# A change to a kernel

A Trainium2 kernel in raw Bass. Each change is traced through the code before it is run; then its result is given, and at the end why.

## The inputs

From the reference program:

~~~python
D_MODEL = 1024
BATCH = 1
SEQ = 1024
DEPTH = 1
MEM_LEN = 256
HEAD_DIM = 64
EPS = 1e-6
N_LRU_HEADS = 6
D_LRU = N_LRU_HEADS * HEAD_DIM
CONV_WIDTH = 4
LRU_C = 8.0
N_SWA_HEADS = 6
N_SWA_KV = 2
SWA_GROUP = N_SWA_HEADS // N_SWA_KV
D_SWA = N_SWA_HEADS * HEAD_DIM
D_SWA_KV = N_SWA_KV * HEAD_DIM
WINDOW = 128
BLOCK = 128
N_MEM_HEADS = 4
D_MEM = N_MEM_HEADS * HEAD_DIM
D_MIX = D_LRU + D_SWA + D_MEM
D_IN = 2 * D_LRU + D_SWA + 2 * D_SWA_KV + D_MEM
N_EXPERTS = 32
TOP_K = 4
D_FF = D_MODEL
SWIGLU_ALPHA = 1.702
SWIGLU_LIMIT = 7.0
MOE_BLOCK = 128
kernel_name = "hymba_style_rglru_swa_sink_mem_moe"
_drawn_inputs = setup_inputs
def setup_inputs(seed: int = 0) -> dict:
    key = jax.random.key(seed)
    ks = jax.random.split(key, 32)
    f32 = jnp.float32
    L = DEPTH
    def nrm(k, shape, scale):
        return jax.random.normal(k, shape, f32) * scale
    def gain(k, shape):
        return 1.0 + 0.05 * jax.random.normal(k, shape, f32)
    u = jax.random.uniform(ks[8], (L, D_LRU), f32, 0.9, 0.999)
    a0 = u ** (1.0 / LRU_C)
    lam = jnp.log(a0) - jnp.log1p(-a0)
    return {
        "x": jax.random.normal(ks[0], (BATCH, SEQ, D_MODEL), f32),
        "mem": jax.random.normal(ks[1], (BATCH, MEM_LEN, D_MODEL), f32),
        "g_mix": gain(ks[2], (L, D_MODEL)),
        "w_in": nrm(ks[3], (L, D_MODEL, D_IN), D_MODEL ** -0.5),
        "conv_w": nrm(ks[4], (L, CONV_WIDTH, D_LRU), CONV_WIDTH ** -0.5),
        "conv_b": nrm(ks[5], (L, D_LRU), 0.02),
        "lru_wa": nrm(ks[6], (L, N_LRU_HEADS, HEAD_DIM, HEAD_DIM), HEAD_DIM ** -0.5),
        "lru_ba": nrm(ks[7], (L, D_LRU), 0.02),
        "lru_wx": nrm(ks[9], (L, N_LRU_HEADS, HEAD_DIM, HEAD_DIM), HEAD_DIM ** -0.5),
        "lru_bx": nrm(ks[10], (L, D_LRU), 0.02),
        "lru_lambda": lam,
        "q_norm_swa": gain(ks[11], (L, HEAD_DIM)),
        "k_norm_swa": gain(ks[12], (L, HEAD_DIM)),
        "swa_sinks": nrm(ks[13], (L, N_SWA_HEADS), 0.5),
        "g_mem": gain(ks[14], (L, D_MODEL)),
        "w_mem_kv": nrm(ks[15], (L, D_MODEL, 2 * D_MEM), D_MODEL ** -0.5),
        "q_norm_mem": gain(ks[16], (L, HEAD_DIM)),
        "k_norm_mem": gain(ks[17], (L, HEAD_DIM)),
        "g_out_lru": gain(ks[18], (L, D_LRU)),
        "g_out_swa": gain(ks[19], (L, D_SWA)),
        "g_out_mem": gain(ks[20], (L, D_MEM)),
        "w_out": nrm(ks[21], (L, D_MIX, D_MODEL), D_MIX ** -0.5),
        "g_ffn": gain(ks[22], (L, D_MODEL)),
        "w_router": nrm(ks[23], (L, D_MODEL, N_EXPERTS), D_MODEL ** -0.5),
        "b_router": nrm(ks[24], (L, N_EXPERTS), 0.01),
        "w1": nrm(ks[25], (L, N_EXPERTS, D_MODEL, 2 * D_FF), D_MODEL ** -0.5),
        "b1": nrm(ks[26], (L, N_EXPERTS, 2 * D_FF), 0.02),
        "w2": nrm(ks[27], (L, N_EXPERTS, D_FF, D_MODEL), D_FF ** -0.5),
        "b2": nrm(ks[28], (L, N_EXPERTS, D_MODEL), 0.02),
    }
def setup_inputs(seed=0):
    import zlib
    import numpy as np
    out = dict(_drawn_inputs(seed))
    spreads = {}
    factors = {'lru_ba': 6.807, 'lru_bx': 3.945, 'swa_sinks': 6.046, 'b1': 6.773, 'b2': 7.801}
    for name, (base, spread) in spreads.items():
        noise = np.random.default_rng([zlib.crc32(name.encode()), seed]).standard_normal(out[name].shape)
        drawn = base * np.exp(spread * noise) if base else spread * noise
        out[name] = __import__('jax').numpy.asarray(drawn.astype(out[name].dtype))
    for name, factor in factors.items():
        out[name] = (out[name] * factor).astype(out[name].dtype)
    return out
~~~

## The kernel

This version passes the check below. Parts that the changes do not touch are left out, as marked.

~~~python
from contextlib import ExitStack
import concourse.bass as bass
from concourse import mybir
F32 = mybir.dt.float32
F32R = mybir.dt.float32r
F16 = mybir.dt.float16
BF16 = mybir.dt.bfloat16
I32 = mybir.dt.int32
U32 = mybir.dt.uint32
ALU = mybir.AluOpType
ACT = mybir.ActivationFunctionType
AX_X = mybir.AxisListType.X
P = 128
D = 1024
S = 1024
NT = S // P
KD = D // P
MEM = 256
DH = 64
# ... lines 20 to 23 left out
E = 32
TOPK = 4
FF = 1024
HALF = 512
EPS = 1e-6
LIMIT = 7.0
ALPHA = 1.702
PASS = 2 * P
MAXPART = S // PASS
NPASS = 50
XW = D + E
SLOT = 2048
NSLOT = 12
# ... lines 37 to 43 stand in the diff
C_GMIX, C_GMEM, C_CONVW, C_CONVB, C_BA, C_BX, C_LAM, C_QS, C_KS, C_QM, C_KM, C_GOL, C_GOS, C_GOM = (
    0, 8, 16, 28, 31, 34, 37, 40, 41, 42, 43, 44, 47, 50)
NCOL = 52
# ... lines 47 to 50 left out
def hymba_layer(nc, x, mem, g_mix, w_in, conv_w, conv_b, lru_wa, lru_ba, lru_wx, lru_bx, lru_lambda,
# ... lines 52 to 54 left out
    with ExitStack() as ctx:
        def sb(name, shape, dt=F32):
            return ctx.enter_context(nc.sbuf_tensor(name, shape, dt))
        def sem(name):
# ... lines 59 to 62 left out
        ident = sb("ident", [P, P])
# ... lines 64 to 77 left out
        TE, TPART, TTWO, TDBL, TALL = 0, P, 2 * P, 3 * P, 4 * P
# ... lines 79 to 82 left out
        idx_cur = sb("idx_cur", [P, 2], I32)
        no_index = sb("no_index", [P, 2], I32)
        pad = sb("pad", [P, 2])
        gate_cur = sb("gate_cur", [P, 2])
# ... lines 87 to 91 left out
        xh = sb_early("xh", [P, NT, D])
# ... lines 93 to 131 left out
        xrT = [uT[:, 9 + i, :].rearrange("p (k t) -> p k t", k=KD) for i in range(2)]
        lg, ex, mask, tmpe = (sqtmp[:, 1, i * NT * E:(i + 1) * NT * E].rearrange("p (t e) -> p t e", t=NT)
                              for i in range(4))
        gates, posm = (a[:, :, :].rearrange("p a b -> p (a b)")[:, 0:NT * E].rearrange("p (t e) -> p t e", t=NT)
                       for a in (km, vm))
        gatesT, b2_sb = uT[:, 11, :], uT[:, 12, :]
        b1_raw = uT[0:2 * E, 0:2, :].rearrange("p a b -> p (a b)")
        early.close()
        w_hi = [sb(f"w_hi{i}", [P, 4, HALF], F32R) for i in range(SPLIT)]
        w_lo = [sb(f"w_lo{i}", [P, 4, HALF], F32R) for i in range(SPLIT)]
# ... lines 142 to 157 stand in the diff
        x_in = [sem(f"x_in{i}") for i in range(2)]
        wA_in = [sem(f"wA_in{i}") for i in range(2)]
        wB_in = [sem(f"wB_in{i}") for i in range(3)]
        xrow_out = [sem(f"xrow_out{i}") for i in range(2)]
        gates_out, init_out = sem("gates_out"), sem("init_out")
        pool_const = sem("pool_const")
        dve_const = sem("dve_const")
        pool_step, dve_step = sem("pool_step"), sem("dve_step")
        sq_sum = sem("sq_sum")
        ms_ready = sem("ms_ready")
        rt_ready = sem("rt_ready")
        scaled = sem("scaled")
        tr_done, tr_out = sem("tr_done"), sem("tr_out")
        mkv_done, mkv_out = sem("mkv_done"), sem("mkv_out")
        in_done, in_out = sem("in_done"), sem("in_out")
        conv_done = sem("conv_done")
        gate_mm, gate_act = sem("gate_mm"), sem("gate_act")
        ab_ready, frac_ready, root_ready = sem("ab_ready"), sem("frac_ready"), sem("root_ready")
        gelu_done, ylru, lru_sq, lru_ss = sem("gelu_done"), sem("ylru"), sem("lru_sq"), sem("lru_ss")
        nsq, nss, nroot, normed = sem("nsq"), sem("nss"), sem("nroot"), sem("normed")
        sc_done, sc_out, nmx_ready, exp_done, sink_in, sink_exp = map(
            sem, "sc_done sc_out nmx_ready exp_done sink_in sink_exp".split())
        pt_done, pt_act, pt_dve, pv_done, o_ready, o_ss, yt_done, yt_out = map(
            sem, "pt_done pt_act pt_dve pv_done o_ready o_ss yt_done yt_out".split())
        grp_ms, grp_root, grp_rs = sem("grp_ms"), sem("grp_root"), sem("grp_rs")
        op_done, op_out, h_sq, h_ms, h_root, xr_ready = map(
            sem, "op_done op_out h_sq h_ms h_root xr_ready".split())
        xt_done, xt_out, lg_done, lg_out = map(sem, "xt_done xt_out lg_done lg_out".split())
        ex_in, ex_done, mask_ready, pos_done, gates_ready, gt_done, gt_out, init_mm, init_ready = map(
            sem, "ex_in ex_done mask_ready pos_done gates_ready gt_done gt_out init_mm init_ready".split())
        ptab_ready, ttab_ps, ttab_ready = sem("ptab_ready"), sem("ttab_ps"), sem("ttab_ready")
        slot_in = [sem(f"slot_in{i}") for i in range(RAW)]
# ... lines 190 to 203 stand in the diff
        zeroed, moe_step = sem("zeroed"), sem("moe_step")
        units = [(h, c) for h in range(2) for c in range(6)]
        units += [(h, c) for c in (K, V) for h in range(2)] + [(h, c) for c in (Q, Q + 1, Q + 2, QM, QM + 1) for h in range(2)]
        upos = {u: i for i, u in enumerate(units)}
        normt = [(uT[:, K, :], S, C_KS), (km[:, :, :].rearrange("p a b -> p (a b)"), 2 * MEM, C_KM)]
        normt += [(uT[:, Q + i, :], S, C_QS) for i in range(3)] + [(uT[:, QM + i, :], S, C_QM) for i in range(2)]
        norm_units = [(h, n) for h in range(2) for n, (_, w, _) in enumerate(normt) if h < w // HALF]
# ... lines 211 to 217 left out
            scb.append(scb[-1] + len(score_banks(kind)))
            hc.append(hc[-1] + heads(kind))
            ytc.append(ytc[-1] + heads(kind) // 2)
# ... lines 221 to 236 stand in the diff
            (C_GMIX, g_mix, KD), (C_GMEM, g_mem, KD), (C_CONVB, conv_b, LT), (C_BA, lru_ba, LT), (C_BX, lru_bx, LT),
            (C_LAM, lru_lambda, LT), (C_GOL, g_out_lru, LT), (C_GOS, g_out_swa, LT), (C_GOM, g_out_mem, 2))]
        vector_rows += [(C_CONVW, 12, 0, P, conv_w[0].rearrange("w (k p) -> (w k) p", p=P))]
# ... lines 240 to 247 left out
        def _(sp):
# ... lines 249 to 269 left out
            def load_slot(e, s):
# ... lines 271 to 275 left out
                sp.dma_start(dst, src.rearrange("o p k c -> (o p) k c")).then_inc(slot_in[s % RAW], 16)
            sp.wait_ge(ylru, 2 * LT)
            sp.dma_start(gbc, g_ffn.to_broadcast([P, D])).then_inc(gbc_in, 16)
# ... lines 279 to 286 left out
            for half in range(2):
                sp.dma_start(b1_raw[half * E:(half + 1) * E, :], b1[0]).then_inc(b1_in, 16)
# ... lines 289 to 296 left out
            with sp.Fori(0, total) as p:
                e_now = sp.value_load(ttab[0:1, bass.ds(p + TE, 1)], min_val=0, max_val=E - 1)
                e_next = sp.value_load(ttab[0:1, bass.ds(p + (TE + 1), 1)], min_val=0, max_val=E - 1)
                for s in range(RAW, RAW + NSLOT):
                    sp.wait_ge(raw_done[s % RAW], p * (NSLOT // RAW) + s // RAW)
                    load_slot(e_now if s < NSLOT else e_next, s % NSLOT)
        @block.gpsimd
        def _(po):
            po.memset(ident[:, :], 0.0).then_inc(pool_step, 1)
# ... lines 306 to 334 left out
            po.dma_start(b_rt[:, :], b_router.to_broadcast([P, E])).then_inc(rt_in, 16)
            po.dma_start(sinkb[:, :], swa_sinks.to_broadcast([P, NQ])).then_inc(rt_in, 16)
# ... lines 337 to 357 left out
            for i in range(NT):
                po.wait_ge(xr_ready, i + 1)
                po.dma_start(xrows[i * P:(i + 1) * P, 0:D], xrow[i % 2]).then_inc(xrow_out[i % 2], 16)
# ... lines 361 to 363 left out
            po.wait_ge(xt_done, 2 * NT)
            po.memset(gatesT, 0.0).then_inc(padded, 1)
            po.memset(b2_sb, 0.0).then_inc(padded, 1)
# ... lines 367 to 372 stand in the diff
            none_reg, last_row = po.alloc_register("none"), po.alloc_register("last_row")
            po.reg_mov(none_reg, 0)
            def by_index(idx, g):
                return bass.IndirectOffsetOnAxis(ap=idx[:, g:g + 1], axis=0)
            def gather_x():
                po.wait_ge(zeroed, 2)
                for g in range(2):
                    po.reg_add(last_row, none_reg, S - 1)
                    po.indirect_dma_start(out=xg[:, g, :], out_offset=None, in_=xrows[:, :],
                                          in_offset=by_index(idx_next, g),
                                          bounds_check=last_row, oob_is_err=False).then_inc(xg_in, 16)
# ... lines 384 to 392 stand in the diff
                dbl = po.value_load(ttab[0:1, bass.ds(p + TDBL, 1)], min_val=0, max_val=NPASS)
                before = (p, dbl)
                def body(groups):
                    po.tensor_tensor(idx_cur[:, :], idx_next[:, :], no_index[:, :], ALU.add).then_inc(idxcur_ready, 1)
                    po.wait_ge(idx_ready, p + 2)
                    for g in groups:
                        po.wait_ge(xgt_done[g], before[g] + 1)
                    po.wait_ge(gate_copied, p + 1)
# ... lines 401 to 416 stand in the diff
                    body((0, 1))
                with po.Else():
                    body((0,))
            po.wait_ge(xg_in, total * 32 + 32)
        @block.scalar
        def _(act_e):
# ... lines 423 to 443 left out
            for u in range(4):
                act_e.wait_ge(mkv_done, u + 1)
                dst = km[:, u, :] if u < 2 else vm[:, u - 2, :]
                act_e.activation(dst, ps[:, u, 0:MEM], ACT.Copy).then_inc(mkv_out, 1)
            def take_unit(i):
# ... lines 449 to 452 left out
                act_e.activation(uT[:, c, h * HALF:(h + 1) * HALF], ps[:, i % 4, :], ACT.Copy).then_inc(in_out, 1)
            def lru_gates(c):
# ... lines 455 to 462 left out
                act_e.activation(lru_tmp[:, 3, :], lru_tmp[:, 1, :], ACT.Tanh, scale=col(C_SP8 + c)).then_inc(ab_ready, 1)
                act_e.activation(lru_tmp[:, 4, :], lru_tmp[:, 1, :], ACT.Exp, scale=col(C_NSP8 + c)).then_inc(ab_ready, 1)
# ... lines 465 to 485 left out
            for h in range(2):
                act_e.wait_ge(nss, len(normt))
                act_e.activation(rroot[0:NH, h * HALF:(h + 1) * HALF], ps[0:NH, 4 + h, :],
                                 ACT.Sqrt, bias=col(C_EPS)[0:NH], scale=1.0 / DH).then_inc(nroot, 1)
# ... lines 490 to 502 left out
            def take_probs(j):
                kind, b = items[j]
                for k in range(0, heads(kind) // 2, 2):
# ... lines 506 to 508 left out
                    act_e.activation(probsT[:, 4 * k:4 * k + 4, :], ps[:, 4, :].rearrange("p (a b) -> p a b", a=4),
                                     ACT.Copy).then_inc(pt_act, 1)
# ... lines 511 to 529 left out
            for i in range(NT):
# ... lines 531 to 536 left out
                for m in range(2):
                    act_e.wait_ge(xt_done, 2 * i + m + 1)
                    if i >= 2:
                        act_e.wait_ge(lg_done, i - 1)
                    act_e.activation(xrT[i % 2][:, 4 * m:4 * m + 4, :],
                                     ps[:, 6, :].rearrange("p (a b) -> p a b", a=4), ACT.Copy).then_inc(xt_out, 1)
            act_e.wait_ge(ex_in, 1)
            act_e.activation(ex[:, :, :], ex[:, :, :], ACT.Exp).then_inc(ex_done, 1)
            for i in range(2):
                act_e.wait_ge(gt_done, 4 * i + 4)
                act_e.wait_ge(padded, 2)
# ... lines 548 to 555 stand in the diff
            act_e.wait_ge(w_used, SPLIT)
            act_e.preload_act_table(ACT.Gelu_apprx_sigmoid)
            for s in range(LEAD):
                act_e.wait_ge(slot_in[s], 16)
# ... lines 560 to 566 stand in the diff
            total = act_e.value_load(ttab[0:1, TALL:TALL + 1], min_val=1, max_val=NPASS)
            with act_e.Fori(0, total) as p:
                two = act_e.value_load(ttab[0:1, bass.ds(p + TTWO, 1)], min_val=0, max_val=1)
                dbl = act_e.value_load(ttab[0:1, bass.ds(p + TDBL, 1)], min_val=0, max_val=NPASS)
                p12 = act_e.snap(p * NSLOT)
# ... lines 572 to 590 stand in the diff
                            act_e.wait_ge(at_done[g], pieces[g] + (j + 1))
# ... lines 592 to 612 stand in the diff
                    body((0,))
        @block.tensor
        def _(pe):
            pe.wait_ge(pool_const, 1)
            pe.wait_ge(vec_in, 16 * NVEC)
            pe.transpose(ps[:, 0, 0:NCOL], vrow[:, :], ident[0:NCOL, 0:NCOL]).then_inc(vec_ps, 1)
# ... lines 619 to 703 left out
            for u, (h, n) in enumerate(norm_units):
# ... lines 705 to 707 left out
                pe.matmul(ps[:, 4 + u % 4, :], headrow[:, 2 * n:2 * n + 2, :].rearrange("p a b -> p (a b)"),
                          rroot[:, h * HALF:(h + 1) * HALF], start=True, stop=True).then_inc(spread, 1)
# ... lines 710 to 727 left out
            def transpose_probs(j):
                kind, b = items[j]
                for k in range(heads(kind) // 2):
# ... lines 731 to 736 left out
                    for a in range(4):
                        h, part = 2 * k + a // 2, a % 2
# ... lines 739 to 787 left out
            def project(i):
                kk = 0
# ... lines 790 to 799 left out
            def route(i):
# ... lines 801 to 813 left out
                m.then_inc(lg_done, 1)
# ... lines 815 to 819 left out
            def token_ids(n, bank):
                pe.wait_ge(onehot_ready, n)
# ... lines 822 to 840 left out
            for i in range(NT):
                pe.transpose(ps[0:E, i // 4, (i % 4) * P:(i % 4 + 1) * P], gates[:, i, :], ident[:, :]).then_inc(gt_done, 1)
# ... lines 843 to 857 left out
            def three(acc, hi, lo, whi, wlo, first, last):
                pe.matmul(acc, hi, whi, start=first, stop=False)
                pe.matmul(acc, hi, wlo, start=False, stop=False)
                return pe.matmul(acc, lo, whi, start=False, stop=last)
            pe.wait_ge(idx_ready, 1)
            pe.wait_ge(xg_in, 32)
            transpose_x(0, 4)
            total = pe.value_load(ttab[0:1, TALL:TALL + 1], min_val=1, max_val=NPASS)
            with pe.Fori(0, total) as p:
                two = pe.value_load(ttab[0:1, bass.ds(p + TTWO, 1)], min_val=0, max_val=1)
                dbl = pe.value_load(ttab[0:1, bass.ds(p + TDBL, 1)], min_val=0, max_val=NPASS)
                uses = pe.snap(p * (NSLOT // RAW))
                p32 = pe.snap(p * 32)
                pieces = (pe.snap(p * 4), pe.snap(dbl * 4))
# ... lines 872 to 883 stand in the diff
                            if j:
                                pe.wait_ge(alo_ready[g], pieces[g] + j)
                            elif g:
                                pe.wait_ge(idx_ready, p + 2)
                            for a in range(2):
                                m = pe.transpose(ps[:, 7 - g, a * P:(a + 1) * P],
                                                 act[:, g, j % 2, a * P:(a + 1) * P], ident[:, :])
                            m.then_inc(at_done[g], 1)
                    def up(s, g):
                        j, kh = s // 2, s % 2
                        wait_words(s)
                        if kh == 0:
                            if j == 0:
                                pe.wait_ge(combined[g], halves[g] + 1)
                            pe.wait_ge(h_free[g], pieces[g] + (j + 1))
                            if j == 0:
                                pe.wait_ge(xlo_ready[g], nth[g] + 1)
                        acc = ps[:, 2 * (j % 2) + g, :]
                        if kh == 1:
                            if j == 0:
                                pe.wait_ge(b1_lo, 1)
                                pe.wait_ge(sel_ready, p + 1)
# ... lines 906 to 939 stand in the diff
                        transpose_x(1, 6)
                        up(1, 0)
                        up(0, 1)
# ... lines 943 to 950 left out
                        if s in (4, 6):
                            transpose_act((s - 4) // 2)
                    pe.wait_ge(xg_in, p32 + 64)
# ... lines 954 to 965 stand in the diff
                    body((0,))
        @block.vector
        def _(dve):
            chain = [0]
            def link(ins):
                chain[0] += 1
                ins.then_inc(dve_step, 1)
                dve.wait_ge(dve_step, chain[0])
# ... lines 974 to 981 left out
            for n, (a, b) in enumerate(((0, 2), (2, 6), (6, 10))):
                dve.wait_ge(sq_sum, b)
                dve.tensor_scalar(st[:, 16 + a:16 + b], st[:, a:b], 1.0 / D, EPS, ALU.mult, ALU.add).then_inc(ms_ready, 1)
# ... lines 985 to 1021 left out
            for c in range(LT):
# ... lines 1023 to 1036 left out
                dve.scalar_tensor_tensor(out=t, in0=w, scalar=1.0, in1=t, op0=ALU.add, op1=ALU.mult).then_inc(frac_ready, 1)
# ... lines 1038 to 1044 left out
                dve.tensor_tensor_scan(u, lru_tmp[:, 4, :], ix, 0.0, ALU.mult, ALU.add).then_inc(ylru, 1)
# ... lines 1046 to 1049 left out
            for h in range(2):
                dve.reciprocal(rroot[0:NH, h * HALF:(h + 1) * HALF],
                               rroot[0:NH, h * HALF:(h + 1) * HALF]).then_inc(rroot_ready, 1)
# ... lines 1053 to 1067 left out
            scale = DH ** -0.5
# ... lines 1069 to 1154 left out
            dve.tensor_scalar(grp[:, 16:24], sso[:, 1, :], 1.0 / (NM * DH), EPS, ALU.mult, ALU.add).then_inc(grp_ms, 1)
            dve.wait_ge(grp_root, 1)
            link(dve.reciprocal(grp[:, 0:24], grp[:, 0:24]))
            def residual(i):
                for g in range(3):
                    for half in range(2):
# ... lines 1161 to 1165 left out
                        dve.scalar_tensor_tensor(out=hh, in0=ps[:, 2 * g + half, :], scalar=grp[:, 8 * g + i:8 * g + i + 1],
                                                 in1=hh, op0=ALU.mult, op1=ALU.add).then_inc(op_out, 1)
            def ffn_norm(i):
                dve.wait_ge(h_sq, i + 1)
                dve.tensor_scalar(st[:, 8 + i:9 + i], st[:, i:i + 1], 1.0 / D, EPS, ALU.mult, ALU.add).then_inc(h_ms, 1)
# ... lines 1171 to 1177 left out
            def take_logits(i):
                dve.wait_ge(lg_done, i + 1)
                dve.tensor_tensor(lg[:, i, :], ps[:, 7, 0:E], b_rt[:, :], ALU.add).then_inc(lg_out, 1)
# ... lines 1181 to 1198 left out
            link(dve.tensor_tensor(mask[:, :, :], ie, idxf[:, :, 0:1].to_broadcast([P, NT, E]), ALU.is_equal))
            for k in range(1, TOPK):
                link(dve.tensor_tensor(tmpe[:, :, :], ie, idxf[:, :, k:k + 1].to_broadcast([P, NT, E]), ALU.is_equal))
                link(dve.tensor_tensor(mask[:, :, :], mask[:, :, :], tmpe[:, :, :], ALU.add))
# ... lines 1203 to 1205 left out
            link(dve.tensor_reduce(st[:, 0:NT], gates[:, :, :], AX_X, ALU.add))
            link(dve.reciprocal(st[:, 8:8 + NT], st[:, 0:NT]))
            dve.tensor_tensor(gates[:, :, :], gates[:, :, :],
                              st[:, 8:8 + NT].rearrange("p (t a) -> p t a", a=1).to_broadcast([P, NT, E]),
                              ALU.mult).then_inc(gates_ready, 1)
# ... lines 1211 to 1217 stand in the diff
                link(dve.scalar_tensor_tensor(out=npass[:, :], in0=cnt[:, :], scalar=float(j * PASS), in1=npass[:, :],
                                              op0=ALU.is_gt, op1=ALU.add))
            link(dve.tensor_scalar(npass[:, 0:1], npass[:, 0:1], 1.0, None, ALU.max))
            link(dve.tensor_tensor_scan(cum[:, :], npass[:, :], npass[:, :], 0.0, ALU.add, ALU.max))
            link(dve.tensor_scalar(tmpe[:, 0, :], cum[:, :], iota_p[:, 0:1], None, ALU.is_le))
            link(dve.tensor_tensor(tmpe[:, 1, :], tmpe[:, 0, :], cum[:, :], ALU.mult))
            link(dve.tensor_reduce(st[:, 16:17], tmpe[:, 0, :], AX_X, ALU.add))
# ... lines 1225 to 1228 left out
            link(dve.tensor_scalar(tmpe[:, 2, :], iota_e[:, :], ptab[:, 0:1], None, ALU.is_equal))
            link(dve.tensor_tensor(tmpe[:, 2, :], tmpe[:, 2, :], cnt[:, :], ALU.mult))
            link(dve.tensor_reduce(st[:, 19:20], tmpe[:, 2, :], AX_X, ALU.add))
            link(dve.scalar_tensor_tensor(out=st[:, 20:21], in0=ptab[:, 1:2], scalar=float(-PASS), in1=st[:, 19:20],
                                          op0=ALU.mult, op1=ALU.add))
# ... lines 1234 to 1236 left out
            flags, upto = dblrow[:, 0:P], dblrow[:, P:2 * P]
            link(dve.tensor_copy(flags, ps[0:1, 4, 2 * P:3 * P]))
            link(dve.tensor_tensor_scan(upto, flags, flags, 0.0, ALU.add, ALU.max))
# ... lines 1240 to 1253 stand in the diff
                dve.wait_ge(moe_step, n)
                dve.scalar_tensor_tensor(out=idx_next[:, :], in0=ps[:, bank, 0:2], scalar=-1.0, in1=pad[:, :],
                                         op0=ALU.add, op1=ALU.add).then_inc(idx_ready, 1)
            def minus_hi(lo, x, hi):
                return dve.tensor_tensor(lo, x, hi.bitcast(F32), ALU.subtract)
            def take_xlo(n, g, bank):
                dve.wait_ge(xhi_ready[g], n)
                minus_hi(xT_lo[g][:, :, :], ps[:, bank:bank + 2, :].rearrange("p m (a b) -> p (m a) b", a=4),
                         xT_hi[g][:, :, :]).then_inc(xlo_ready[g], 1)
            for g in range(2):
                dve.memset(credit[:, g:g + 1], 0.0).then_inc(h_free[g], 2)
                dve.memset(credit[:, 2 + g:3 + g], 0.0).then_inc(combined[g], 2)
            dve.memset(credit[:, 4:5], 0.0).then_inc(w_used, SPLIT)
            dve.wait_ge(xr_ready, NT)
# ... lines 1268 to 1273 stand in the diff
                hh = xh[:, i, half * HALF:(half + 1) * HALF]
                dve.tensor_tensor(hh, ps[:, 2 + u % 2, :], hh, ALU.add).then_inc(init_ready, 1)
            for s in range(LEAD):
                dve.wait_ge(hi_ready, s + 1)
                minus_hi(w_lo[s][:, :, :], slot(s), w_hi[s][:, :, :]).then_inc(raw_done[s], 1)
            take_xlo(1, 0, 4)
            dve.wait_ge(b1_hi, 1)
            minus_hi(b1w[E:2 * E, :], b1_raw[E:2 * E, :], b1w[E:2 * E, :]).then_inc(b1_lo, 1)
            dve.wait_ge(b1_lo, 1)
            dve.wait_ge(init_out, 16 * NT)
            with dve.Fori(0, total) as p:
                e = dve.value_load(ttab[0:1, bass.ds(p + TE, 1)], min_val=0, max_val=E - 1)
                two = dve.value_load(ttab[0:1, bass.ds(p + TTWO, 1)], min_val=0, max_val=1)
# ... lines 1287 to 1370 stand in the diff
                    body((0,))
            for i in range(RAW):
                dve.wait_ge(slot_in[i], total * 32 + 16)
# ... lines 1374 to 1392 left out
~~~

## The check

Each version is built for the chip and then run in the instruction-level simulator with its race detector on. The run must end, and the outputs must be finite and agree with the reference within bounds. A version can fail by a data race, a semaphore race, a deadlock, NaN or inf, wrong values, a read of memory that it has not written, or a refusal by the build. The simulator fills memory that was never written with NaN and refuses most reads of bytes that still belong to an earlier tile.

## Change 1, to the kernel above

~~~diff
--- before.py
+++ after.py
@@ -37,7 +37,6 @@
 RAW = 6
 SPLIT = 4
 LEAD = 3
-WHOLE = (5, 7)
 AHEAD_OOB = 1 << 20
 LRU, GATE, Q, K, V, QM = 0, 3, 6, 9, 10, 11
 NCT = 13
@@ -142,16 +141,16 @@
         xg = sb("xg", [P, 2, XW])
         onehot = sb("onehot", [P, NT, PASS], F16)
         iota_s = sb("iota_s", [P, S + PASS], F16)
-        place = sb("place", [P, NT, E], F16)
         xT_hi, xT_lo = ([sb(f"{n}0", [P, KD, P], F32R)] for n in ("xT_hi", "xT_lo"))
-        xT_f = sb("xT_f", [P, KD // 2, P])
         b1w = sb("b1w", [2 * E, 2 * FF], F32R)
         for n, tiles in (("xT_hi", xT_hi), ("xT_lo", xT_lo)):
             tiles.append(sb(f"{n}1", [P, KD, P], F32R))
         actT_hi, actT_lo = ([sb(f"{n}{g}", [P, KD, P], F32R) for g in range(2)] for n in ("actT_hi", "actT_lo"))
         sel = sb("sel", [2 * E, P], F32R)
-        glu, lin, gel, act = (sb(n, [P, 2, 2, HALF // 2]) for n in ("glu", "lin", "gel", "act"))
-        rows = sb("rows", [P, 2, D])
+        limit = sb("limit", [P, HALF // 2, 2])
+        hm = sb("hm", [P, 2, 2, HALF])
+        gel, act = (sb(n, [P, 2, 2, HALF // 2]) for n in ("gel", "act"))
+        y = sb("y", [P, 2, D])
         ps = ctx.enter_context(nc.psum_tensor("ps", [P, 8, HALF], F32))
         mem_in, w_mem_in, vec_in, rt_in, wout_in, kz_in, b2_in, gbc_in = map(
             sem, "mem_in w_mem_in vec_in rt_in wout_in kz_in b2_in gbc_in".split())
@@ -190,14 +189,14 @@
         hi_ready = sem("hi_ready")
         raw_done = [sem(f"raw_done{i}") for i in range(RAW)]
         w_used, y_half = sem("w_used"), sem("y_half")
-        b1_in, b1_hi, b1_lo, sel_ready = map(sem, "b1_in b1_hi b1_lo sel_ready".split())
+        b1_in, b1_plus, b1_hi, b1_lo, sel_ready = map(sem, "b1_in b1_plus b1_hi b1_lo sel_ready".split())
         onehot_ready, ids_done, idx_ready, idxcur_ready, gate_copied = map(
             sem, "onehot_ready ids_done idx_ready idxcur_ready gate_copied".split())
         xg_in = sem("xg_in")
-        (rows_in, scattered, h_free, glu_ready, gel_ready, act_ready, at_done,
+        (scattered, h_free, gel_ready, act_ready, at_done,
          ahi_ready, alo_ready, combined, xgt_done, xhi_ready, xlo_ready) = (
             [sem(f"{n}{g}") for g in range(2)] for n in
-            ("rows_in scattered h_free glu_ready gel_ready act_ready at_done "
+            ("scattered h_free gel_ready act_ready at_done "
              "ahi_ready alo_ready combined xgt_done xhi_ready xlo_ready").split())
         vec_ps, vec_ready, lam_in, lam_exp, gw_in, rroot_ready, spread, lru_gained, kz_zero, padded = map(
             sem, "vec_ps vec_ready lam_in lam_exp gw_in rroot_ready spread lru_gained kz_zero padded".split())
@@ -221,16 +220,12 @@
         ptac = [0]
         for kind, _ in items:
             ptac.append(ptac[-1] + (heads(kind) // 2 + 1) // 2)
-        def whole_of(groups):
-            return WHOLE if len(groups) == 1 else ()
         def next_x_bank(groups):
             return 5 if len(groups) == 1 else 4
         def ids_bank(groups):
             return 3 if len(groups) == 1 else 6
         def y_bank(groups, g, b):
             return 4 * b + g if len(groups) == 2 else 1 + 3 * b
-        def counted(s, whole):
-            return 2 if s - 1 in whole else 1
         def slot(s):
             return ring[:, (s % RAW) * SLOT:(s % RAW + 1) * SLOT].rearrange("p (k c) -> p k c", k=4)
         vector_rows = [(base, k, 0, P, v[0].rearrange("(k p) -> k p", p=P)) for base, v, k in (
@@ -367,6 +362,8 @@
             po.memset(xg[:, :, :], 0.0).then_inc(zeroed, 1)
             po.iota(iota_s[:, :], [[1, S + PASS]], base=0, channel_multiplier=0,
                     allow_small_or_imprecise_dtypes=True).then_inc(zeroed, 1)
+            po.memset(limit[:, :, 0], LIMIT).then_inc(zeroed, 1)
+            po.memset(limit[:, :, 1], LIMIT + 1.0).then_inc(zeroed, 1)
             po.wait_ge(gates_ready, 1)
             po.dma_start(xrows.rearrange("(t p) c -> p t c", p=P)[:, :, D:XW], gates[:, :, :]).then_inc(gates_out, 16)
             po.wait_ge(gates_out, 16)
@@ -384,9 +381,8 @@
             po.wait_ge(idx_ready, 1)
             gather_x()
             po.wait_ge(init_out, 16 * NT)
-            po.memset(rows[:, :, :], 0.0).then_inc(zeroed, 1)
             po.memset(no_index[:, :], 0).then_inc(zeroed, 1)
-            po.wait_ge(zeroed, 4)
+            po.wait_ge(zeroed, 5)
             total = po.value_load(ttab[0:1, TALL:TALL + 1], min_val=1, max_val=NPASS)
             with po.Fori(0, total) as p:
                 two = po.value_load(ttab[0:1, bass.ds(p + TTWO, 1)], min_val=0, max_val=1)
@@ -401,16 +397,11 @@
                     gather_x()
                     po.wait_ge(idxcur_ready, p + 1)
                     for g in groups:
-                        po.reg_add(last_row, none_reg, S - 1)
-                        po.indirect_dma_start(out=rows[:, g, :], out_offset=None, in_=out[0],
-                                              in_offset=by_index(idx_cur, g),
-                                              bounds_check=last_row, oob_is_err=False).then_inc(rows_in[g], 16)
-                    for g in groups:
                         po.wait_ge(combined[g], before[g] * 2 + 4)
                         po.reg_add(last_row, none_reg, S - 1)
-                        po.indirect_dma_start(out=out[0], out_offset=by_index(idx_cur, g), in_=rows[:, g, :],
-                                              in_offset=None, bounds_check=last_row,
-                                              oob_is_err=False).then_inc(scattered[g], 16)
+                        po.indirect_dma_start(out=out[0], out_offset=by_index(idx_cur, g), in_=y[:, g, :],
+                                              in_offset=None, bounds_check=last_row, oob_is_err=False,
+                                              compute_op=ALU.add).then_inc(scattered[g], 16)
                     for g in groups:
                         po.wait_ge(scattered[g], before[g] * 16 + 16)
                 with po.If(two > 0):
@@ -548,8 +539,6 @@
                 act_e.activation(gatesT[0:E, i * HALF:(i + 1) * HALF], ps[0:E, i, :], ACT.Copy).then_inc(gt_out, 1)
             def take_xhi(n, g, bank):
                 act_e.wait_ge(xgt_done[g], n)
-                if g == 0:
-                    act_e.activation(xT_f[:, :, :], ps[:, bank + 1, :].rearrange("p (a b) -> p a b", a=4), ACT.Copy)
                 act_e.activation(xT_hi[g][:, :, :], ps[:, bank:bank + 2, :].rearrange("p m (a b) -> p (m a) b", a=4),
                                  ACT.Copy).then_inc(xhi_ready[g], 1)
             act_e.wait_ge(op_done, 6 * NT)
@@ -560,7 +549,7 @@
                 act_e.activation(w_hi[s][:, :, :], slot(s), ACT.Copy).then_inc(hi_ready, 1)
             act_e.wait_ge(ttab_ready, 1)
             take_xhi(1, 0, 4)
-            act_e.wait_ge(b1_in, 32)
+            act_e.wait_ge(b1_plus, 1)
             act_e.wait_ge(lg_done, NT)
             act_e.activation(b1w[:, :], b1_raw, ACT.Copy).then_inc(b1_hi, 1)
             act_e.wait_ge(init_out, 16 * NT)
@@ -572,19 +561,16 @@
                 p32 = act_e.snap(p * 32)
                 pieces = (act_e.snap(p * 4), act_e.snap(dbl * 4))
                 def body(groups):
-                    whole = whole_of(groups)
                     def split_hi(s):
-                        if s in whole:
-                            return
                         act_e.wait_ge(slot_in[s % RAW], p32 + 16 * (s // RAW + 1))
-                        act_e.wait_ge(w_used, p12 + (s + 1 - (SPLIT if s - SPLIT in whole else 0)))
-                        act_e.activation(w_hi[s % SPLIT][:, :, :], slot(s), ACT.Copy).then_inc(hi_ready, counted(s, whole))
+                        act_e.wait_ge(w_used, p12 + (s + 1))
+                        act_e.activation(w_hi[s % SPLIT][:, :, :], slot(s), ACT.Copy).then_inc(hi_ready, 1)
                     def gelu(j):
                         for g in groups:
-                            act_e.wait_ge(glu_ready[g], pieces[g] + (j + 1))
+                            act_e.wait_ge(h_free[g], pieces[g] + (j + 3))
                             if j >= 2:
                                 act_e.wait_ge(act_ready[g], pieces[g] + (j - 1))
-                            act_e.activation(gel[:, g, j % 2, :], glu[:, g, j % 2, :],
+                            act_e.activation(gel[:, g, j % 2, :], hm[:, g, j % 2, :].rearrange("p (n two) -> p two n", two=2)[:, 0, :],
                                              ACT.Gelu_apprx_sigmoid).then_inc(gel_ready[g], 1)
                     def take_ahi(j):
                         for g in groups:
@@ -592,21 +578,35 @@
                             act_e.activation(actT_hi[g][:, 2 * j:2 * j + 2, :],
                                              ps[:, 7 - g, 0:256].rearrange("p (a b) -> p a b", a=2),
                                              ACT.Copy).then_inc(ahi_ready[g], 1)
+                    def combine(b):
+                        if b == 0:
+                            act_e.wait_ge(idxcur_ready, p + 1)
+                            act_e.wait_ge(gate_copied, p + 1)
+                            act_e.wait_ge(y_half, p + 1)
+                        else:
+                            act_e.wait_ge(w_used, p12 + (SPLIT + 12))
+                        for g in groups:
+                            act_e.activation(y[:, g, b * HALF:(b + 1) * HALF], ps[:, y_bank(groups, g, b), :], ACT.Copy,
+                                             scale=gate_cur[:, g:g + 1]).then_inc(combined[g], 1)
                     split_hi(3)
                     if len(groups) == 2:
                         take_xhi(dbl + 1, 1, 6)
                     split_hi(4)
                     for j in range(4):
+                        gelu(j)
                         split_hi(2 * j + 5)
-                        gelu(j)
-                        if j == 3:
+                        if j == 3 and len(groups) == 2:
                             take_xhi(p + 2, 0, next_x_bank(groups))
                         if j:
                             take_ahi(j - 1)
                         split_hi(2 * j + 6)
                     take_ahi(3)
+                    if len(groups) == 1:
+                        take_xhi(p + 2, 0, next_x_bank(groups))
                     split_hi(13)
                     split_hi(14)
+                    combine(0)
+                    combine(1)
                 with act_e.If(two > 0):
                     body((0, 1))
                 with act_e.Else():
@@ -872,12 +872,8 @@
                 halves = (pe.snap(p * 2), pe.snap(dbl * 2))
                 nth = (p, dbl)
                 def body(groups):
-                    whole = whole_of(groups)
                     def wait_words(s):
-                        if s in whole:
-                            pe.wait_ge(slot_in[s % RAW], p32 + 16 * (s // RAW + 1))
-                        else:
-                            pe.wait_ge(raw_done[s % RAW], uses + (s // RAW + 1))
+                        pe.wait_ge(raw_done[s % RAW], uses + (s // RAW + 1))
                     def transpose_act(j):
                         for g in groups:
                             pe.wait_ge(act_ready[g], pieces[g] + (j + 1))
@@ -906,34 +902,27 @@
                             pe.matmul(acc, sel[:, :], b1w[:, j * HALF:(j + 1) * HALF], start=False, stop=False)
                         for k in range(4):
                             kk = 4 * kh + k
-                            if s in whole:
-                                m = pe.matmul(acc, xT_f[:, k, :], slot(s)[:, k, :], start=kk == 0, stop=kk == KD - 1)
-                            else:
-                                m = three(acc, xT_hi[g][:, kk, :], xT_lo[g][:, kk, :],
-                                          w_hi[s % SPLIT][:, k, :], w_lo[s % SPLIT][:, k, :], kk == 0, kk == KD - 1)
+                            m = three(acc, xT_hi[g][:, kk, :], xT_lo[g][:, kk, :],
+                                      w_hi[s % SPLIT][:, k, :], w_lo[s % SPLIT][:, k, :], kk == 0, kk == KD - 1)
                         if g == groups[-1]:
-                            if s in whole:
-                                m.then_inc(raw_done[s % RAW], 1)
-                            else:
-                                m.then_inc(w_used, counted(s, whole))
-                    def down(s):
+                            m.then_inc(w_used, 1)
+                    def down(s, b):
                         j = s - 8
-                        wait_words(s)
-                        for b in range(2):
-                            if j == 0 and b == 1 and len(groups) == 2:
-                                pe.wait_ge(xlo_ready[0], p + 2)
-                            for g in groups:
-                                if j == 0 and b == 0 and len(groups) == 2:
+                        if b == 0:
+                            wait_words(s)
+                        for g in groups:
+                            if b == 0:
+                                pe.wait_ge(alo_ready[g], pieces[g] + (j + 1))
+                                if j == 0 and len(groups) == 2:
                                     pe.wait_ge(h_free[g], pieces[g] + 5)
-                                if b == 0:
-                                    pe.wait_ge(alo_ready[g], pieces[g] + (j + 1))
-                                for k in range(2):
-                                    m = three(ps[:, y_bank(groups, g, b), :], actT_hi[g][:, 2 * j + k, :],
-                                              actT_lo[g][:, 2 * j + k, :], w_hi[s % SPLIT][:, 2 * k + b, :],
-                                              w_lo[s % SPLIT][:, 2 * k + b, :], j == 0 and k == 0, j == 3 and k == 1)
-                            if j == 3 and b == 0:
-                                m.then_inc(y_half, 1)
-                        m.then_inc(w_used, counted(s, whole))
+                            for k in range(2):
+                                m = three(ps[:, y_bank(groups, g, b), :], actT_hi[g][:, 2 * j + k, :],
+                                          actT_lo[g][:, 2 * j + k, :], w_hi[s % SPLIT][:, 2 * k + b, :],
+                                          w_lo[s % SPLIT][:, 2 * k + b, :], j == 0 and k == 0, j == 3 and k == 1)
+                        if b:
+                            m.then_inc(w_used, 1)
+                        elif j == 3:
+                            m.then_inc(y_half, 1)
                     up(0, 0)
                     pe.wait_ge(idx_ready, p + 1)
                     if len(groups) == 2:
@@ -954,12 +943,22 @@
                     for g in range(2):
                         pe.wait_ge(combined[g], halves[g] + 2)
                     transpose_x(0, next_x_bank(groups))
-                    down(8)
-                    transpose_act(2)
-                    down(9)
+                    down(8, 0)
+                    if len(groups) == 2:
+                        down(9, 0)
+                        transpose_act(2)
+                        pe.wait_ge(xlo_ready[0], p + 2)
+                        down(8, 1)
+                        down(9, 1)
+                    else:
+                        down(8, 1)
+                        transpose_act(2)
+                        down(9, 0)
+                        down(9, 1)
                     transpose_act(3)
-                    down(10)
-                    down(11)
+                    for s in (10, 11):
+                        down(s, 0)
+                        down(s, 1)
                 with pe.If(two > 0):
                     body((0, 1))
                 with pe.Else():
@@ -1211,7 +1210,7 @@
             dve.wait_ge(pos_done, 1)
             link(dve.scalar_tensor_tensor(out=posm[:, :, :], in0=ps[:, 2, 0:NT * E].rearrange("p (t e) -> p t e", t=NT),
                                           scalar=1.0, in1=mask[:, :, :], op0=ALU.add, op1=ALU.mult))
-            link(dve.tensor_scalar(place[:, :, :], posm[:, :, :], -1.0, None, ALU.add))
+            link(dve.tensor_scalar(posm[:, :, :], posm[:, :, :], -1.0, None, ALU.add))
             link(dve.tensor_copy(cnt[:, :], ps[:, 3, 0:E]))
             link(dve.tensor_scalar(npass[:, :], cnt[:, :], 0.0, None, ALU.is_gt))
             for j in range(1, MAXPART):
@@ -1240,14 +1239,15 @@
             link(dve.tensor_tensor(ttab[0:1, TDBL:TDBL + P], upto, flags, ALU.subtract))
             dve.tensor_copy(ttab[0:1, 0:3 * P], ps[0:1, 4, 0:3 * P]).then_inc(ttab_ready, 1)
             dve.wait_ge(ttab_ready, 1)
-            dve.wait_ge(zeroed, 2)
+            dve.wait_ge(zeroed, 4)
             total = dve.value_load(ttab[0:1, TALL:TALL + 1], min_val=1, max_val=NPASS)
             def make_onehot(n):
                 e = dve.value_load(ttab[0:1, bass.ds(n + TE, 1)], min_val=0, max_val=E - 1)
                 part = dve.value_load(ttab[0:1, bass.ds(n + TPART, 1)], min_val=0, max_val=MAXPART)
-                dve.tensor_tensor(onehot[:, :, :],
-                                  iota_s[:, bass.ds(part * PASS, PASS)].rearrange("p (a s) -> p a s", a=1).to_broadcast([P, NT, PASS]),
-                                  place[:, :, bass.ds(e, 1)].to_broadcast([P, NT, PASS]), ALU.is_equal).then_inc(onehot_ready, 1)
+                slots = iota_s[:, bass.ds(part * PASS, PASS)]
+                for i in range(NT):
+                    m = dve.tensor_scalar(onehot[:, i, :], slots, posm[:, i, bass.ds(e, 1)], None, ALU.is_equal)
+                m.then_inc(onehot_ready, 1)
             def make_idx(n, bank):
                 dve.wait_ge(ids_done, n)
                 dve.tensor_scalar(pad[:, :], ps[:, bank, 0:2], 0.0, float(AHEAD_OOB), ALU.is_equal, ALU.mult).then_inc(moe_step, 1)
@@ -1268,6 +1268,9 @@
             make_onehot(0)
             make_idx(1, 6)
             make_onehot(1)
+            dve.wait_ge(b1_in, 32)
+            odd = b1_raw.rearrange("p (n two) -> p two n", two=2)[:, 1, :]
+            dve.tensor_scalar(odd, odd, 1.0, None, ALU.add).then_inc(b1_plus, 1)
             for u in range(2 * NT):
                 i, half = u // 2, u % 2
                 dve.wait_ge(init_mm, u + 1)
@@ -1287,84 +1290,71 @@
                 dbl = dve.value_load(ttab[0:1, bass.ds(p + TDBL, 1)], min_val=0, max_val=NPASS)
                 p12 = dve.snap(p * NSLOT)
                 pieces = (dve.snap(p * 4), dve.snap(dbl * 4))
-                rows16 = (dve.snap(p * 16 + 16), dve.snap(dbl * 16 + 16))
                 used = dve.snap(p * NSLOT + SPLIT)
-                uses = dve.snap(p * (NSLOT // RAW))
-                dve.wait_ge(combined[0], p * 2 + 2)
-                dve.wait_ge(combined[1], dbl * 2 + 2)
-                dve.tensor_tensor(sel[:, :], ident[0:2 * E, bass.ds(e, 1)].to_broadcast([2 * E, P]),
-                                  ident[0:2 * E, bass.ds(e + E, 1)].to_broadcast([2 * E, P]), ALU.add).then_inc(sel_ready, 1)
-                dve.wait_ge(xg_in, p * 32 + 32)
-                dve.tensor_copy(gate_cur[:, :].rearrange("p (g a) -> p g a", a=1),
-                                xg[:, :, bass.ds(e + D, 1)]).then_inc(gate_copied, 1)
                 def body(groups):
-                    whole = whole_of(groups)
                     def split_lo(s):
-                        if s in whole:
-                            return
                         dve.wait_ge(hi_ready, p12 + (s + 1))
                         minus_hi(w_lo[s % SPLIT][:, :, :], slot(s), w_hi[s % SPLIT][:, :, :]).then_inc(raw_done[s % RAW], 1)
                     def clamp(j):
-                        if 2 * j + 1 in whole:
-                            dve.wait_ge(raw_done[(2 * j + 1) % RAW], uses + ((2 * j + 1) // RAW + 1))
-                        else:
-                            dve.wait_ge(w_used, used + (2 * j + 2))
+                        dve.wait_ge(w_used, used + (2 * j + 2))
                         for g in groups:
                             n = pieces[g]
                             if j >= 2:
                                 dve.wait_ge(act_ready[g], n + (j - 1))
-                            pair = ps[:, 2 * (j % 2) + g, :].rearrange("p (n two) -> p two n", two=2)
-                            dve.tensor_scalar(glu[:, g, j % 2, :], pair[:, 0, :], LIMIT, None, ALU.min).then_inc(glu_ready[g], 1)
-                            dve.tensor_scalar(lin[:, g, j % 2, :], pair[:, 1, :], LIMIT, -LIMIT, ALU.min,
-                                              ALU.max).then_inc(h_free[g], 1)
+                            dve.tensor_tensor(hm[:, g, j % 2, :], ps[:, 2 * (j % 2) + g, :],
+                                              limit[:, :, :].rearrange("p n two -> p (n two)"), ALU.min).then_inc(h_free[g], 1)
                     def times_gelu(j):
                         for g in groups:
                             dve.wait_ge(gel_ready[g], pieces[g] + (j + 1))
                             dve.wait_ge(h_free[g], pieces[g] + (j + 3))
                             if j >= 2:
                                 dve.wait_ge(at_done[g], pieces[g] + (j - 1))
-                            dve.scalar_tensor_tensor(out=act[:, g, j % 2, :], in0=lin[:, g, j % 2, :], scalar=1.0,
-                                                     in1=gel[:, g, j % 2, :], op0=ALU.add, op1=ALU.mult).then_inc(act_ready[g], 1)
+                            dve.scalar_tensor_tensor(out=act[:, g, j % 2, :], scalar=1.0 - LIMIT, op0=ALU.max,
+                                                     in0=hm[:, g, j % 2, :].rearrange("p (n two) -> p two n", two=2)[:, 1, :],
+                                                     in1=gel[:, g, j % 2, :], op1=ALU.mult).then_inc(act_ready[g], 1)
                     def take_alo(j):
                         for g in groups:
                             dve.wait_ge(ahi_ready[g], pieces[g] + (j + 1))
                             minus_hi(actT_lo[g][:, 2 * j:2 * j + 2, :],
                                      ps[:, 7 - g, 0:256].rearrange("p (a b) -> p a b", a=2),
                                      actT_hi[g][:, 2 * j:2 * j + 2, :]).then_inc(alo_ready[g], 1)
-                    def combine(b):
-                        if b == 0:
-                            dve.wait_ge(y_half, p + 1)
-                        else:
-                            dve.wait_ge(w_used, used + 12)
-                        for g in groups:
-                            if b == 0:
-                                dve.wait_ge(rows_in[g], rows16[g])
-                            rb = rows[:, g, b * HALF:(b + 1) * HALF]
-                            dve.scalar_tensor_tensor(out=rb, in0=ps[:, y_bank(groups, g, b), :], scalar=gate_cur[:, g:g + 1], in1=rb,
-                                                     op0=ALU.mult, op1=ALU.add).then_inc(combined[g], 1)
+                    def select_expert():
+                        dve.tensor_tensor(sel[:, :], ident[0:2 * E, bass.ds(e, 1)].to_broadcast([2 * E, P]),
+                                          ident[0:2 * E, bass.ds(e + E, 1)].to_broadcast([2 * E, P]), ALU.add).then_inc(sel_ready, 1)
+                    def take_gates():
+                        dve.wait_ge(combined[0], p * 2 + 2)
+                        dve.wait_ge(combined[1], dbl * 2 + 2)
+                        dve.wait_ge(xg_in, p * 32 + 32)
+                        dve.tensor_copy(gate_cur[:, :].rearrange("p (g a) -> p g a", a=1),
+                                        xg[:, :, bass.ds(e + D, 1)]).then_inc(gate_copied, 1)
+                    select_expert()
                     split_lo(3)
                     if len(groups) == 2:
                         take_xlo(dbl + 1, 1, 6)
+                    take_gates()
                     split_lo(4)
                     for j in range(4):
                         clamp(j)
                         if j == 0:
                             dve.wait_ge(idxcur_ready, p + 1)
                             make_idx(p + 2, ids_bank(groups))
-                        split_lo(2 * j + 5)
+                        if j < 3:
+                            split_lo(2 * j + 5)
+                        times_gelu(j)
                         if j == 3:
-                            take_xlo(p + 2, 0, next_x_bank(groups))
-                        times_gelu(j)
+                            if len(groups) == 2:
+                                take_xlo(p + 2, 0, next_x_bank(groups))
+                            split_lo(11)
                         if j:
                             take_alo(j - 1)
                         split_lo(2 * j + 6)
                         if j == 1:
                             make_onehot(p + 2)
                     take_alo(3)
+                    if len(groups) == 1:
+                        take_xlo(p + 2, 0, next_x_bank(groups))
                     split_lo(13)
-                    combine(0)
                     split_lo(14)
-                    combine(1)
                 with dve.If(two > 0):
                     body((0, 1))
                 with dve.Else():
~~~

### Trace

1. The diff, hunk by hunk.
- `WHOLE`, `whole_of`, `counted` go: every word takes the hi/lo path.
- Tiles: `place`, `xT_f`, `glu`, `lin`, `rows` out; `limit`, `hm`, `y` in, after `sel`.
- Semaphores: `b1_plus` in; `rows_in`, `glu_ready` out.
- Pool: two `limit` memsets on `zeroed`; row gather and `rows` memset gone; scatter becomes `compute_op=ALU.add` from `y`.
- ScalarE: `gelu` reads `hm`; `combine` moves here; `take_xhi` moves for one group.
- TensorE: `down(s, b)` reordered.
- VectorE: `posm` replaces `place`; eight `tensor_scalar` build `onehot`; `b1_raw` odd columns get +1; `clamp` is one `tensor_tensor`; `select_expert` and `take_gates` move.

2. Arithmetic. Odd columns carry lin+1, `limit` caps them at 8 and `max` with 1-7=-6 floors them, which equals clip(lin,-7,7)+1. Even columns cap at 7. `b1_raw` +1 precedes both the hi copy (`act_e.wait_ge(b1_plus, 1)`) and the lo subtraction (`b1_hi`). The algebra closes.

3. Accumulating scatter. Can two adds hit one row in flight? Groups of one pass hold different tokens of one expert, and padding indices are pushed out by `AHEAD_OOB`. The next pass scatters after `po.wait_ge(scattered[g], before[g] * 16 + 16)`. The first add follows `po.wait_ge(init_out, 16 * NT)`. The Trainium skill requires accumulate on the GpSimd queue, unique indices within one DMA, and a wait between accumulates on the same bytes; these lines give all three.

4. `y` reuse. `combine(0)` waits `idxcur_ready` p+1, which Pool raises after the previous body's `scattered` waits. Closed. `gate_cur`: `take_gates` waits `combined[0]` 2p+2 (credit 2 plus 2 per pass) and `combined[1]` 2dbl+2, so earlier readers are done; `combine` waits `gate_copied` p+1. Closed.

5. `sel` is written without the `combined` wait. Do pass p-1 readers remain? VectorE ended that pass with `split_lo(14)`, hence hi 14, hence `w_used` p12+15, which is 11 increments after the credit of 4: words 0..10. All `up` matmuls are finished. Closed.

6. Deadlock, two groups. Word 12 needs 9 increments, so `down(8, 1)`. That waits `xlo_ready[0]` p+2. VectorE reaches `take_xlo` after `times_gelu(3)`, before `split_lo(12)`; ScalarE reaches `take_xhi` before `split_hi(12)`. `transpose_act(2)` needs `alo_ready` 2, given by `take_alo(1)` at j=2. `split_hi(11)` needs 8 increments, the `up` words. `down(11, 0)` needs `take_alo(3)`, after word 12, itself after `down(8, 1)`. Words 13 and 14 need `down(9, 1)` and `down(10, 1)`; `combine(1)` needs 12 increments. No cycle.

7. One group. y banks are 1 and 4, next-x banks 5 and 6, h banks 0 and 2, transpose bank 7. The later `take_xlo` blocks nothing in `down`; the next `up(0, 0)` waits `xlo_ready[0]`. No cycle, no bank shared.

8. `zeroed`: xg, iota, two `limit` memsets make 4, `no_index` 5; VectorE waits 4, Pool 5. `posm` is a 4-byte [P,1] scalar; counts up to 1280 are exact in F16. `posm` is a view of `vm` and is now read inside the loop; the allocation of `vm` is left out, so whether those bytes survive cannot be settled.

9. `limit` and placement. `early.close()` frees the early tiles, `xh = sb_early("xh", ...)` among them, and the late tiles reuse that space. Yet `xh` is live after that: `dve.tensor_tensor(hh, ps[:, 2 + u % 2, :], hh, ALU.add)` reads and writes it, and it stays live until `init_out`. Which late tiles may be written before then?

10. In bytes, old order: w_hi and w_lo 65536, xg 8448, onehot 4096, iota_s 2560, place 512, xT pair 8192, xT_f 2048, b1w 8192: end 99584. Nearly all of these are written before `init_out` (only w_hi[3] and w_lo[3], 8 KiB holes, are not). So a 32768-byte `xh` cannot lie below 99584 without the passing version damaging it, given allocation in order from the freed base. What follows (xT_hi1, actT, sel, glu, rows) was first written only after `init_out`; even the `rows` memset stood behind that wait, and `b1w` is allocated before the second xT pair. The ordering fits a region shared with `xh`.

11. New offsets: b1w ends at 97024; the xT pair adds 8192, actT 16384, sel 512; `limit` is 122112..124160. To miss it, `xh` would have to start at 124160 or later and end at 156928 or later. The usable space is about 208 KiB, leaving about 55,900 for `ring` (49152) and every other permanent tile, with any early tiles allocated after `xh` on top. That hardly fits. A start between 99584 and 122112 puts `limit` inside `xh`.

12. Effect. Pool runs the `limit` memsets after `xt_done` 2*NT and before `gates_ready`, while the residual sits in `xh`: 512 fp32 of one token tile become 7 and 8. VectorE waits `zeroed` 4 before the init adds, so the accesses are ordered and this is no race. The adds then write their sums over `limit`, and every `clamp` takes a minimum with those values. All finite, all wrong. No line refreshes `limit` after `init_out`.

13. Weighing. Semaphores, banks and arithmetic close. The `limit` overlap, if the early tiles lie as step 10 infers, is certain on every schedule and ordered, so wrong values come first; `posm` in `vm` is a second, unsettled risk of the same class. The exact address of `xh` is in left-out lines, so a pass remains possible. Forecast: finite outputs that disagree with the reference.

Verdict before the run: it gives wrong values (chance of passing: 37 in 100).

### Result

The version read memory that it had not written, or went out of bounds.

~~~text
RuntimeError: Attempt to read data for sbuf tensor xh (id: 34) accessed memory that's potentially conflicting with
  - limit (line 56, 
~~~

## Trying a fix

Steps 9 to 12 found this: the message names `xh` (id: 34) as the tensor read and `limit` (line 56, where the text is cut) as the conflicting owner. Both memsets must follow `init_out`, with a VectorE wait; `y` and `hm` already follow it.

~~~diff
--- before.py
+++ after.py
@@ -363,6 +363,4 @@
             po.iota(iota_s[:, :], [[1, S + PASS]], base=0, channel_multiplier=0,
                     allow_small_or_imprecise_dtypes=True).then_inc(zeroed, 1)
-            po.memset(limit[:, :, 0], LIMIT).then_inc(zeroed, 1)
-            po.memset(limit[:, :, 1], LIMIT + 1.0).then_inc(zeroed, 1)
             po.wait_ge(gates_ready, 1)
             po.dma_start(xrows.rearrange("(t p) c -> p t c", p=P)[:, :, D:XW], gates[:, :, :]).then_inc(gates_out, 16)
@@ -382,4 +380,6 @@
             gather_x()
             po.wait_ge(init_out, 16 * NT)
+            po.memset(limit[:, :, 0], LIMIT).then_inc(zeroed, 1)
+            po.memset(limit[:, :, 1], LIMIT + 1.0).then_inc(zeroed, 1)
             po.memset(no_index[:, :], 0).then_inc(zeroed, 1)
             po.wait_ge(zeroed, 5)
@@ -1240,5 +1240,5 @@
             dve.tensor_copy(ttab[0:1, 0:3 * P], ps[0:1, 4, 0:3 * P]).then_inc(ttab_ready, 1)
             dve.wait_ge(ttab_ready, 1)
-            dve.wait_ge(zeroed, 4)
+            dve.wait_ge(zeroed, 2)
             total = dve.value_load(ttab[0:1, TALL:TALL + 1], min_val=1, max_val=NPASS)
             def make_onehot(n):
@@ -1285,4 +1285,5 @@
             dve.wait_ge(b1_lo, 1)
             dve.wait_ge(init_out, 16 * NT)
+            dve.wait_ge(zeroed, 5)
             with dve.Fori(0, total) as p:
                 e = dve.value_load(ttab[0:1, bass.ds(p + TE, 1)], min_val=0, max_val=E - 1)
~~~

`limit` is now first written after `xh` has been stored, and the first `clamp` follows `zeroed` 5. The early waits need only 2, from `xg` and `iota_s`; Pool still reaches 5 in total, and its `init_out` wait depends on nothing behind the new VectorE wait. No tile moves. The remaining risk is `posm` in `vm`, whose left-out placement may clash with a late tile, or another fault first reached inside the loop. A pass is likelier than not. Chance of passing: 77 in 100.

The patched version passed the check.

The pass confirms that first writing `limit` after `init_out` removes the conflict; the patched version was not run on a chip. It cures the fault and keeps the whole change. The two memsets now stand after the initial adds and the store of `xh`. In the change they stood before those adds, because VectorE waited for `zeroed` 4 first. The store that raises `init_out` is in left-out lines, so that it has finished reading `xh` by then is taken from the count `16 * NT` and from the pass. `dve.wait_ge(zeroed, 5)` also waits for `no_index`, which VectorE does not read: a little more order than needed.

## Why change 1 failed

A late tile placed in bytes freed by `early.close()` may be written only once the early tile's data there is no longer needed; the check refuses most reads, through the early tile, of bytes that the late tile wrote last. Before the change, the late tiles beyond `b1w` were first written after `init_out`, which protected the residual. By the code a chip would be harmed too (not run): up to 512 fp32 per partition become 7 and 8, and the adds then overwrite the limits.

The trace in hindsight. Steps 9 to 11 found the overlap, and their byte sums recount correctly. The false step is 12, carried into 13: "All finite, all wrong", with "wrong values come first". It assumed that the simulator would let the overwritten bytes be read because the accesses were ordered. The guard refuses that read whatever the order, so the run ended before any outputs were compared.

A smaller correction. Step 12 says "one token tile", but 2048 bytes may straddle two 4096-byte token rows.

The second risk, `posm` in `vm`, is also in the patched version, which passed, so it was no failure of this check.

To carry over. When a new tile takes bytes freed by an early close and is written before the old tile's last read, compare its byte range with that tile's lifetime. Most reads of the old tile's overwritten bytes are refused by this simulator, ordered or not, before wrong values are compared.
